# A change to a kernel

A Trainium2 kernel in Tile. Each change is traced through the code before it is run; then its result is given, and at the end why.

## The inputs

From the reference program:

~~~python
D_MODEL = 1024
BATCH = 1
SEQ = 256
DEPTH = 2
N_META = 16
BLOCK = 128
WINDOW = 128
RET_HEADS = 8
RET_QK_DIM = D_MODEL // 16
RET_V_DIM = D_MODEL // 8
ATT_Q_HEADS = 8
ATT_KV_HEADS = 2
ATT_GROUP = ATT_Q_HEADS // ATT_KV_HEADS
ATT_HEAD_DIM = D_MODEL // 16
ROPE_DIM = ATT_HEAD_DIM // 4
ROPE_THETA = 500000.0
XPOS_THETA = 10000.0
D_FF = 4 * D_MODEL
EPS = 1e-6
NEG_INF = -1e30
RET_QK = RET_HEADS * RET_QK_DIM
RET_V = RET_HEADS * RET_V_DIM
ATT_Q = ATT_Q_HEADS * ATT_HEAD_DIM
ATT_KV = ATT_KV_HEADS * ATT_HEAD_DIM
SPLITS = (RET_QK, RET_QK, RET_V, RET_V, ATT_Q, ATT_KV, ATT_KV, D_MODEL, D_MODEL)
D_IN = sum(SPLITS)
kernel_name = "hybrid_retention_swa_gated_encoder"
_drawn_inputs = setup_inputs
def setup_inputs(seed: int = 0) -> dict:
    key = jax.random.key(seed)
    ks = jax.random.split(key, 14)
    f = jnp.float32
    nrm = lambda k, shape, s: jax.random.normal(k, shape, f) * s
    heads = np.arange(RET_HEADS)
    base = np.log(-np.log(1.0 - 2.0 ** (-5.0 - heads))).astype(np.float32)
    return {
        "x": nrm(ks[0], (BATCH, SEQ, D_MODEL), 1.0),
        "meta_tokens": nrm(ks[1], (N_META, D_MODEL), 1.0),
        "w_in": nrm(ks[2], (DEPTH, D_MODEL, D_IN), D_MODEL ** -0.5),
        "w_ret_o": nrm(ks[3], (DEPTH, RET_V, D_MODEL), RET_V ** -0.5),
        "w_att_o": nrm(ks[4], (DEPTH, ATT_Q, D_MODEL), ATT_Q ** -0.5),
        "w_mix_o": nrm(ks[5], (DEPTH, D_MODEL, D_MODEL), D_MODEL ** -0.5),
        "w_ff1": nrm(ks[6], (DEPTH, D_MODEL, D_FF), D_MODEL ** -0.5),
        "w_ff2": nrm(ks[7], (DEPTH, D_FF, D_MODEL), D_FF ** -0.5),
        "norm_mix_pre": 1.0 + nrm(ks[8], (DEPTH, D_MODEL), 0.02),
        "norm_mix_post": 1.0 + nrm(ks[9], (DEPTH, D_MODEL), 0.02),
        "norm_ff_pre": 1.0 + nrm(ks[10], (DEPTH, D_MODEL), 0.02),
        "norm_ff_post": 1.0 + nrm(ks[11], (DEPTH, D_MODEL), 0.02),
        "ret_decay": jnp.asarray(base)[None, None, :] + nrm(ks[12], (DEPTH, 2, RET_HEADS), 0.05),
        "attn_sink": nrm(ks[13], (DEPTH, ATT_Q_HEADS), 0.5),
    }
def setup_inputs(seed=0):
    import zlib
    import numpy as np
    out = dict(_drawn_inputs(seed))
    spreads = {}
    factors = {'norm_ff_pre': 2.819, 'norm_ff_post': 3.083, 'attn_sink': 8.0, 'norm_mix_post': 2.899}
    for name, (base, spread) in spreads.items():
        noise = np.random.default_rng([zlib.crc32(name.encode()), seed]).standard_normal(out[name].shape)
        drawn = base * np.exp(spread * noise) if base else spread * noise
        out[name] = __import__('jax').numpy.asarray(drawn.astype(out[name].dtype))
    for name, factor in factors.items():
        out[name] = (out[name] * factor).astype(out[name].dtype)
    return out
~~~

## The kernel

This version passes the check below.

~~~python
from contextlib import ExitStack
import numpy as np
import concourse.bass as bass
import concourse.tile as tile
from concourse import mybir
from concourse._compat import with_exitstack
F32 = mybir.dt.float32
F32R = mybir.dt.float32r
F16 = mybir.dt.float16
BF16 = mybir.dt.bfloat16
AF = mybir.ActivationFunctionType
ALU = mybir.AluOpType
PSUM = bass.MemoryType.PSUM
P = 128
D = 1024
KD = D // P
SEQ = 256
NM = 16
T = SEQ + NM
DEPTH = 2
WIN = 128
FF = 4 * D
KF = FF // P
UNITS = 46 + 4 + 8 + 8 + 32 + 32
TW = 400
LAG = 4
F = [8, 9, 6, 6, 2, 7, 2, 5, 4]
BEHIND = 4
SUM = 8
LAG0 = 4
WARM = 10
MATS = ["eye", "cen", "o1024", "o128", "blk"]
@with_exitstack
def encoder(ctx: ExitStack, tc: tile.TileContext, order, w, h_in, gains, dec, decm, sink, sinkm, tabs, mats, esel, masks, rel, relm, grow, out):
    nc = tc.nc
    V, A, PE = nc.vector, nc.scalar, nc.tensor
    mul, add, sub, mn = ALU.mult, ALU.add, ALU.subtract, ALU.min
    def pool(name, bufs=1, **kw):
        return ctx.enter_context(tc.tile_pool(name=name, bufs=bufs, **kw))
    const = pool("const")
    big = pool("big")
    ring = pool("ring", 4)
    one = pool("one")
    two = pool("two", 2)
    four = pool("four", 4)
    psum = pool("psum", space=PSUM)
    BANKS = {"a": 3, "s": 2, "t": 2, "o": 1}
    turn = [0]
    def slot(i, name, shape=(KD, T), dt=F32):
        return big.tile([P] + list(shape), dt, tag=f"b{i}", name=name)
    def rows(t):
        return [t[:, k] for k in range(t.shape[1])]
    def half(i, name, dt=F32):
        return rows(slot(i, name, (4, T), dt))
    def bank(tag, shape=None):
        t = psum.tile([P, 512], F32, tag=tag, name="ps_" + tag, bufs=BANKS[tag])
        if shape is None:
            return t
        n = int(np.prod(shape))
        v = t[:, :n]
        if len(shape) == 2:
            v = v.rearrange("p (a b) -> p a b", a=shape[0])
        elif len(shape) == 3:
            v = v.rearrange("p (a b c) -> p a b c", a=shape[0], b=shape[1])
        return v
    def wide():
        turn[0] += 1
        return "asatats"[turn[0] % 7]
    def f(t):
        return t.bitcast(F32)
    def stt(o, a, s, b, op0=mul, op1=mul):
        V.scalar_tensor_tensor(out=o, in0=a, scalar=s, in1=b, op0=op0, op1=op1)
    def split(xh, xl, x):
        A.activation(xh, x, AF.Copy)
        V.tensor_tensor(out=xl, in0=x, in1=f(xh), op=sub)
    def load(ap, dt=F32, name=None):
        t = const.tile(list(ap.shape), dt, name=name)
        nc.sync.dma_start(t, ap)
        return t
    count = {"load": 0}
    raws = []
    held = {}
    rounded = []
    def fetch(parts=1):
        i = count["load"]
        count["load"] += 1
        raw = ring.tile([P, D], F32, tag="raw", name="raw", bufs=3)
        n = D // parts
        cuts = [slice(j * n, (j + 1) * n) for j in range(parts)]
        raws.append((raw, cuts))
        for c in cuts:
            nc.sync.dma_start(raw[:, c], w[i][:, c])
            yield
    def unit(*name):
        i = len(order)
        order.append(name)
        if not raws:
            list(fetch())
        raw, cuts = raws.pop(0)
        wh = ring.tile([P, D], F32R, tag="wh", name="wh")
        wl = ring.tile([P, D], F32R, tag="wl", name="wl")
        for c in cuts:
            if i in held:
                with tc.issue_after(held[i]):
                    A.activation(wh[:, c], raw[:, c], AF.Copy)
            else:
                rounded.append(A.activation(wh[:, c], raw[:, c], AF.Copy).ins)
            V.tensor_tensor(out=wl[:, c], in0=raw[:, c], in1=f(wh[:, c]), op=sub)
        return wh, wl
    def mm3(ps, ah, al, bh, bl, first=True, last=True):
        PE.matmul(ps, ah, bh, start=first, stop=False)
        PE.matmul(ps, ah, bl, start=False, stop=False)
        return PE.matmul(ps, al, bh, start=False, stop=last)
    deferred = []
    def flush():
        while deferred:
            deferred.pop(0)()
    def product(x, c0, tag, *name):
        wh, wl = unit(*name)
        ps = bank(tag, [T])
        for k in range(KD):
            sl = slice(k * P, (k + 1) * P)
            ins = mm3(ps[:, c0:], wh[:, sl], wl[:, sl], x[0][:, k, c0:], x[1][:, k, c0:], k == 0, k == KD - 1)
            if k == LAG and deferred:
                with tc.issue_after(ins.ins):
                    flush()
            yield ins, ps
    def proj(x, c0, tag, *name):
        for _, ps in product(x, c0, tag, *name):
            pass
        return ps
    def newton(y1, x, e, y, w2):
        sq = A.activation(w2, y, AF.Square)
        if e:
            stt(w2, x, e, w2, op0=add)
        else:
            V.tensor_tensor(out=w2, in0=x, in1=w2, op=mul)
        if y1 is not None:
            stt(y1, w2, 3.0, y, op0=sub)
        return sq
    idle = const.tile([P, P], F32, name="idle")
    V.memset(idle, 0.0)
    def warm(n):
        ps = bank("t", [P])
        for _ in range(n):
            tc.keep_in_program_order(PE.matmul(ps, idle, idle, start=True, stop=True))
    def mean(parts, c0):
        ms = bank("o", [T])
        for i, p in enumerate(parts):
            PE.matmul(ms[:, c0:], mat["o1024"], p[:, c0:], start=i == 0, stop=i == len(parts) - 1)
        return ms
    def rsqrt(y1, ms, c0):
        y = two.tile([P, T], F32, tag="t1", name="y")
        w2 = two.tile([P, T], F32, tag="t2", name="w2")
        A.activation(y[:, c0:], ms[:, c0:], AF.Ln)
        A.activation(y[:, c0:], y[:, c0:], AF.Exp, scale=-0.5)
        return y, w2, newton(None if y1 is None else y1[:, c0:], ms[:, c0:], 0.0, y[:, c0:], w2[:, c0:])
    warm(WARM)
    h = const.tile([P, KD, T], F32, name="h")
    g = const.tile([P, DEPTH, 4, KD], F32, name="g")
    heads = [slot(5 + i, "leads", (2, D)) for i in range(2)]
    leads = [heads[j // 2][:, j % 2] for j in range(4)]
    def lead_in(queue, j, c):
        c = slice(512 * c, 512 * c + 512)
        queue.dma_start(leads[j][:, c], w[j][:, c])
    lead_in(nc.scalar, 0, 0)
    nc.sync.dma_start(g, gains)
    nc.sync.dma_start(h[:, 0], h_in[:, 0])
    lead_in(nc.scalar, 0, 1)
    A.preload_act_table_set("natural_log_exp_and_others")
    nc.sync.dma_start(h[:, 1], h_in[:, 1])
    for j in range(1, 4):
        lead_in(nc.sync, j, 0)
        nc.sync.dma_start(h[:, 2 * j:2 * j + 2], h_in[:, 2 * j:2 * j + 2])
        lead_in(nc.sync, j, 1)
    count["load"] = 4
    for _ in range(3):
        list(fetch())
    eps = const.tile([P, 1], F32, name="eps")
    V.memset(eps, 1e-6)
    def square(src, c0):
        sq = two.tile([P, T], F32, tag="sq", name="sq", bufs=3)
        A.activation(sq[:, c0:], src, AF.Square)
        return sq
    def enter(l, n, c0, update):
        x = slot(0, "uh", dt=F32R), slot(1, "ul", dt=F32R)
        ss = one.tile([P, T], F32, tag="ss", name="ss")
        lag = KD if n else LAG0
        def accumulate(k):
            sq = square(h[:, k, c0:], c0)
            if k == 0:
                V.tensor_scalar(out=ss[:, c0:], in0=sq[:, c0:], scalar1=8e-6, scalar2=None, op0=add)
            else:
                V.tensor_tensor(out=ss[:, c0:], in0=ss[:, c0:], in1=sq[:, c0:], op=add)
        for k in range(KD):
            if update:
                update(k)
            gk = g[:, l, n, k:k + 1]
            A.activation(x[0][:, k, c0:], h[:, k, c0:], AF.Copy, scale=gk)
            stt(x[1][:, k, c0:], h[:, k, c0:], gk, f(x[0][:, k, c0:]), op1=sub)
            if k >= lag:
                accumulate(k - lag)
        if update and n == 0:
            for k in range(KD - lag, KD):
                accumulate(k)
        return x, ss, accumulate
    def lead():
        x = slot(0, "uh", dt=F32R), slot(1, "ul", dt=F32R)
        s8 = slot(7, "s8")
        ss = one.tile([P, T], F32, tag="ss", name="ss")
        ps = [bank("asas"[m], [T]) for m in range(4)]
        behind = {}
        def put(e, method, *args, **kw):
            if e in behind:
                with tc.issue_after(behind[e]):
                    ins = method(*args, **kw)
            else:
                ins = method(*args, **kw)
            behind[e] = ins.ins
        def squares(j):
            put("A", A.activation, s8[:, 2 * j:2 * j + 2], h[:, 2 * j:2 * j + 2], AF.Square)
        def add_squares(j):
            put("V", V.scalar_tensor_tensor, out=s8[:, 0:2], in0=s8[:, 0:2], scalar=4e-6 if j == 1 else 0.0, in1=s8[:, 2 * j:2 * j + 2], op0=add, op1=add)
        for k in range(KD):
            j, c = k // 2, slice(k % 2 * 512, k % 2 * 512 + 512)
            if k % 2 == 0:
                order.append(("lead", j))
                wh = ring.tile([P, D], F32R, tag="wh", name="wh")
                wl = ring.tile([P, D], F32R, tag="wl", name="wl")
            gk = g[:, 0, 0, k:k + 1]
            put("A", A.activation, wh[:, c], leads[j][:, c], AF.Copy)
            put("A", A.activation, x[0][:, k], h[:, k], AF.Copy, scale=gk)
            put("V", V.scalar_tensor_tensor, out=x[1][:, k], in0=h[:, k], scalar=gk, in1=f(x[0][:, k]), op0=mul, op1=sub)
            put("V", V.tensor_tensor, out=wl[:, c], in0=leads[j][:, c], in1=f(wh[:, c]), op=sub)
            if k in (3, 5, 7):
                squares((k - 3) // 2)
            if k in (6, 7):
                add_squares(k - 5)
            for m in range(4):
                o = k % 2 * 512 + m * P
                mm3(ps[m], wh[:, o:o + P], wl[:, o:o + P], x[0][:, k], x[1][:, k], k == 0, k == KD - 1)
        squares(3)
        add_squares(3)
        put("V", V.tensor_tensor, out=ss, in0=s8[:, 0], in1=s8[:, 1], op=add)
        return x, ss, ps
    def leave(l, n, c0, products, init=None):
        yg = slot(4, "yg")
        ss = one.tile([P, T], F32, tag="ss", name="ss2")
        for m, ps in products:
            sq = square(ps[:, c0:], c0)
            A.activation(yg[:, m, c0:], ps[:, c0:], AF.Copy, scale=g[:, l, n, m:m + 1])
            if m == 0 and init is None:
                V.tensor_scalar(out=ss[:, c0:], in0=sq[:, c0:], scalar1=8e-6, scalar2=None, op0=add)
            elif m < KD - 1:
                V.tensor_tensor(out=ss[:, c0:], in0=(init if m == 0 else ss)[:, c0:], in1=sq[:, c0:], op=add)
        y1 = one.tile([P, T], F32, tag="rb", name="y1")
        ms = mean([ss, sq], c0)
        warm(10)
        y, w2, sq = rsqrt(None, ms, c0)
        held[len(order) + 3] = sq.ins
        def update(k):
            yk = yg[:, k, c0:]
            if k == 0:
                V.tensor_tensor(out=yk, in0=yk, in1=y[:, c0:], op=mul)
                stt(yk, w2[:, c0:], 3.0, yk, op0=sub)
                stt(h[:, k, c0:], yk, -0.5, h[:, k, c0:], op1=add)
                stt(y1[:, c0:], w2[:, c0:], 3.0, y[:, c0:], op0=sub)
            else:
                stt(yk, yk, -0.5, y1[:, c0:])
                V.tensor_tensor(out=h[:, k, c0:], in0=h[:, k, c0:], in1=yk, op=add)
        return update
    mat = {}
    def zeros(shape, name, dt=F32):
        t = const.tile(shape, dt, name=name)
        nc.gpsimd.memset(f(t) if dt == F32R else t, 0.0)
        return t
    kblk = [zeros([P, 4, 4, 32], f"kblk{i}", F32R) for i in range(3)]
    vblk = zeros([P, 4, 32], "vblk")
    kal = zeros([P, 2, T], "kal", F32R)
    ql1 = zeros([P, 4, T], "ql1", F32R)
    lows, odds = slice(64, 128), (slice(32, 64), slice(96, 128))
    def fourfold(x):
        return x.unsqueeze(1).to_broadcast([x.shape[0], 4, 16])
    def late_constants():
        es_sb = load(esel, name="esel")
        mask = load(masks, BF16, name="mask")
        rel_sb = load(rel, F16, name="rel")
        relm_sb = load(relm, F16, name="relm")
        sk = load(sink, name="sk")
        skm = load(sinkm, name="skm")
        de = load(dec, name="de")
        dem = load(decm, name="dem")
        A.activation(de, de, AF.Exp)
        A.activation(dem, dem, AF.Exp)
        for x in (de, dem):
            V.tensor_scalar(out=x, in0=x, scalar1=-1.0, scalar2=None, op0=mul)
        skn = const.tile(list(sk.shape), F32, name="skn")
        skmn = const.tile(list(skm.shape), F32, name="skmn")
        V.tensor_scalar(out=skn, in0=sk, scalar1=-1.0, scalar2=None, op0=mul)
        V.tensor_scalar(out=skmn, in0=skm, scalar1=-1.0, scalar2=None, op0=mul)
        return es_sb, mask, rel_sb, relm_sb, skn, skmn, de, dem
    XOR16 = [i ^ 16 for i in range(32)]
    XOR8 = [i ^ 8 for i in range(32)]
    for l in range(DEPTH):
        c0 = 16 * l
        if l == 0:
            u, ss, early = lead()
        else:
            u, ss, _ = enter(l, 0, 0, update)
            early = [proj(u, 0, "asas"[i], "v_r", i) for i in range(4)]
        if l == 0:
            mat_sb = load(mats, name="mats")
            mat.update((n, mat_sb[:, i]) for i, n in enumerate(MATS))
        tab = one.tile([P, 4, T], F32, tag="tab", name="tab")
        nc.sync.dma_start(tab, tabs)
        rb = one.tile([P, T], F32, tag="rb", name="rb")
        *_, sq = rsqrt(rb, mean([ss], 0), 0)
        if l == 0:
            held[len(order) + 2] = sq.ins
        early.append(proj(u, 0, "a", "v_r", 4))
        def rotated(ps, base, perm, cc):
            sl = slice(cc, T)
            t1 = two.tile([P, T], F32, tag="t1", name="t1")
            t2 = two.tile([P, T], F32, tag="t2", name="t2")
            V.tensor_tensor(out=t1[:, sl], in0=ps[:, sl], in1=tab[:, base + 1, sl], op=mul)
            V.stream_shuffle(t2[:, sl], t1[:, sl], perm)
            V.tensor_tensor(out=t1[:, sl], in0=ps[:, sl], in1=tab[:, base, sl], op=mul)
            V.tensor_tensor(out=t2[:, sl], in0=t1[:, sl], in1=t2[:, sl], op=add)
            return t2
        pads = slot("10a", "pads", (896,))
        vtm = pads[:, 0:512].rearrange("p (a c k) -> p a c k", a=4, c=4)
        va_pad = [pads[:, 512:704], pads[:, 704:896]]
        V.memset(pads, 0.0)
        vr = slot(2, "vr", (2, D))
        vm = one.tile([P, 8, P], F32R, tag="vm", name="vm")
        if l == 0:
            cst = late_constants()
            m0 = slot(7, "m0", (2176,))
            qblk, pm, pmblk, pmt, ka0 = (m0[:, a:b] for a, b in ((0, 512), (512, 784), (784, 1296), (1296, 1552), (1552, 1824)))
            V.memset(qblk, 0.0)
        es_sb, mask, rel_sb, relm_sb, skn, skmn, de, dem = cst
        ka = [one.tile([P, T], F32R, tag=f"ka{i}", name="ka") for i in range(2)]
        halves = slice(0, 64), slice(64, 128)
        qa = slot(8, "qa", (2, 4, T), F32R)
        vat = one.tile([P, T], F32, tag="vat", name="vat")
        tpv = {}
        def value_r(hh):
            q, m = hh // 4, hh % 4
            if m == 0:
                tpv[q] = bank("s", [4, P]), [bank("t") for _ in range(2)]
            tpm, tps = tpv[q]
            vt = two.tile([P, T], F32, tag="t1", name="vt")
            stt(vt, early.pop(0) if early else proj(u, 0, "a", "v_r", hh), -0.5, rb)
            mine = vtm[:, m]
            V.tensor_copy(mine[:, :, 16 * (m % 2):16 * (m % 2) + 16], fourfold(vt[:, 0:16]))
            def centre():
                PE.matmul(tpm[:, m], mine, mat["cen"], start=True, stop=True)
                for c in range(2):
                    PE.matmul(tps[c][:, m * P:(m + 1) * P], vt[:, 16 + c * P:16 + (c + 1) * P], mat["cen"], start=True, stop=True)
                if m == 3:
                    for c in range(2):
                        A.activation(vr[:, c, q * 512:(q + 1) * 512], tps[c], AF.Copy)
                    A.activation(vm[:, 4 * q:4 * q + 4], tpm, AF.Copy)
                    for r in odds:
                        low = vm[r, 4 * q:4 * q + 4]
                        V.tensor_tensor(out=low, in0=tpm[r], in1=f(low), op=sub)
            deferred.append(centre)
            if early:
                flush()
        def key_a():
            r = rotated(proj(u, 0, "a", "k_a", 0), 2, XOR8, 0)
            for a in range(2):
                for b in range(2):
                    A.activation(ka[a][halves[b]], r[halves[a]], AF.Copy)
            for a in range(2):
                V.tensor_tensor(out=kal[halves[a], a], in0=r[halves[a]], in1=f(ka[a][halves[a]]), op=sub)
            if l == 0:
                V.tensor_copy(ka0, r)
        def query_a(t):
            r = rotated(proj(u, c0, "a", "q_a", t), 2, XOR8, c0)
            for a in range(2):
                hi, lo = halves[a], halves[1 - a]
                A.activation(qa[hi, a, t, c0:], r[hi, c0:], AF.Copy, scale=-0.125)
                stt(qa[lo, a, t, c0:], r[hi, c0:], -0.125, f(qa[hi, a, t, c0:]), op1=sub)
            if l == 0:
                for gg in range(2):
                    rows = slice(64 * gg, 64 * gg + 64)
                    o = P * t + 32 * t + 16 * gg
                    V.tensor_scalar(out=qblk[rows, o:o + 16], in0=r[rows, 0:16], scalar1=-0.125, scalar2=None, op0=mul)
        for hh in range(5):
            value_r(hh)
            if hh in (2, 3):
                stt(tab[:, hh], tab[:, hh], -0.5, rb)
        key_a()
        for i in range(3):
            value_r(5 + i)
            query_a(i)
        stt(vat, proj(u, 0, "a", "v_a", 0), -0.5, rb)
        query_a(3)
        for i in range(2):
            stt(tab[:, i], tab[:, i], -0.5, rb)
        vmp = one.tile([P, P], F32R, tag="vmp", name="vmp")
        for gg in range(2):
            V.tensor_copy(vblk[64 * gg:64 * gg + 64, :, 16 * gg:16 * gg + 16], fourfold(vat[64 * gg:64 * gg + 64, 0:16]))
        tp = bank("t")
        for c in range(2):
            PE.transpose(tp[:, c * P:(c + 1) * P], vat[:, 16 + c * P:16 + (c + 1) * P], mat["eye"])
        PE.transpose(tp[:, 256:384], vblk, mat["eye"])
        for c in range(2):
            V.tensor_copy(va_pad[c].rearrange("p (a b) -> p a b", a=3)[:, 0::2], tp[:, c * P:(c + 1) * P].rearrange("p (a b) -> p a b", a=2))
        V.tensor_copy(vmp, tp[:, 256:384])
        for r in odds:
            V.tensor_tensor(out=vmp[r], in0=tp[r, 256:384], in1=f(vmp[r]), op=sub)
        qk = [slot(3 + i, "qk", (2, 4, T), F32R) if i == 0 else slot(9, "qkl", (2, 4, T), F32R) for i in range(2)]
        ao = slot(5, "ao", (2, 4, T), F32R)
        ql = slot("10b", "ql", (4, T), F32R), ql1
        nc.gpsimd.memset(f(ql[0][halves[1]]), 0.0)
        gt = slot(4, "gt")
        thr = slot(6, "thr")
        gate = {"g_r": rows(gt), "gate_r": rows(thr)}
        queue = []
        for t in range(4):
            queue += [("q_r", t), ("g_r", 2 * t), ("k_r", t), ("g_r", 2 * t + 1)]
        queue += [(n, m) for n in ("gate_r", "gate_a") for m in range(KD)]
        current = []
        anchor = [None]
        def finish(name, i, ps):
            if name in gate:
                if i == len(gate[name]):
                    gate[name] += half("10b", "tha")
                stt(gate[name][i][:, c0:], ps[:, c0:], -0.5, rb[:, c0:])
            else:
                j, cc = (0, c0) if name == "q_r" else (1, 0)
                r = rotated(ps, 0, XOR16, cc)
                for a in range(2):
                    hi, lo = halves[a], halves[1 - a]
                    x = qk[j][hi, a, i, cc:]
                    A.activation(x, r[hi, cc:], AF.Copy)
                    if j:
                        V.tensor_tensor(out=qk[1][lo, a, i, cc:], in0=r[hi, cc:], in1=f(x), op=sub)
                        V.tensor_copy(kblk[a][:, i, :, 16 * a:16 * a + 16], fourfold(f(qk[1][:, a, i, 0:16])))
                        V.tensor_copy(kblk[2][hi, i, :, 16 * a:16 * a + 16], fourfold(f(x[:, 0:16])))
                    else:
                        A.activation(qk[0][lo, a, i, cc:], r[hi, cc:], AF.Copy)
                        V.tensor_tensor(out=ql[a][hi, i, cc:], in0=r[hi, cc:], in1=f(x), op=sub)
        def fill(n):
            for _ in range(n):
                if not current:
                    if not queue:
                        return
                    name, i = queue.pop(0)
                    cc = 0 if name == "k_r" else c0
                    current.append((name, i, product(u, cc, "a", name, i), [0]))
                name, i, gen, done = current[0]
                ins, ps = next(gen)
                anchor[0] = ins.ins
                done[0] += 1
                if done[0] == KD:
                    list(gen)
                    current.pop()
                    finish(name, i, ps)
        def behind():
            return tc.issue_after(anchor[0])
        def softmax(ps, mk, sn, rs):
            m1 = four.tile([P, 1], F32, tag="m1", name="m1")
            sm = four.tile([P, 1], F32, tag="sm", name="sm")
            ex = two.tile([P, T + 1], F32, tag="tt", name="ex")
            A.activation(ps[:, T:T + 1], sn, AF.Copy)
            V.tensor_tensor_reduce(out=ps[:, :T], in0=ps[:, :T], in1=mk, scale=1.0, scalar=sn, op0=add, op1=mn, accum_out=m1)
            A.activation(ex, ps[:, :T + 1], AF.Exp, scale=-1.0, bias=m1, accum_out=sm)
            V.reciprocal(rs, sm)
            return ex
        if l == 0:
            ps = bank("s")
            for t in range(4):
                PE.matmul(ps[:, :T], qblk[:, t * P:(t + 1) * P], ka0, start=t == 0, stop=t == 3)
            rs = four.tile([P, 1], F32, tag="rs", name="rs")
            ex = softmax(ps, mask[:, 2], skmn[:, l:l + 1], rs)
            V.tensor_scalar(out=pm, in0=ex[:, :T], scalar1=rs, scalar2=None, op0=mul)
            for c in range(4):
                V.tensor_tensor(
                    out=pmblk.rearrange("p (t c g k) -> p t c g k", t=4, c=4, g=2)[:, :, c],
                    in0=mat["blk"].rearrange("p (t g k) -> p t g k", t=4, g=2),
                    in1=pm[:, 0:16].unsqueeze(1).unsqueeze(1).to_broadcast([P, 4, 2, 16]),
                    op=mul,
                )
            tp = bank("t", [2, P])
            for c in range(2):
                PE.transpose(tp[:, c], pm[:, 16 + c * P:16 + (c + 1) * P], mat["eye"])
            V.tensor_copy(pmt.rearrange("p (a b) -> p a b", a=2), tp)
        pmk, pns, pts = {}, {}, {}
        def score(hh):
            t, gg = hh // 2, hh % 2
            if gg == 0:
                pmk[t] = two.tile([P, 2, 4, 32], F32, tag="pmk", name="pmk")
            pns[hh] = []
            for it in range(2):
                ps = bank("s")
                sl = slice(16 + it * P, 16 + (it + 1) * P)
                PE.matmul(ps[:, :T], qa[:, gg, t, sl], ka[gg], start=True, stop=False)
                PE.matmul(ps[:, :T], qa[:, gg, t, sl], kal[:, gg], start=False, stop=True)
                rs = four.tile([P, 1], F32, tag="rs", name="rs")
                ex = softmax(ps, mask[:, it], skn[:, l, hh:hh + 1], rs)
                V.tensor_scalar(out=pmk[t][:, it, :, 16 * gg:16 * gg + 16], in0=fourfold(ex[:, 0:16]), scalar1=rs, scalar2=None, op0=mul)
                pn = four.tile([P, SEQ], F32, tag="sd", name="pn")
                A.activation(pn, ex[:, 16:T], AF.Copy, scale=rs)
                pns[hh].append(pn)
        def turned(hh):
            tp = bank("t", [2, 2, P])
            for it in range(2):
                for c in range(2):
                    PE.transpose(tp[:, c, it], pns[hh][it][:, c * P:(c + 1) * P], mat["eye"])
            pt = four.tile([P, 2, T], F32, tag="pt", name="pt", bufs=3)
            A.activation(pt[:, :, 16:].rearrange("p c (i q) -> p c i q", i=2), tp, AF.Copy)
            if l == 0:
                V.tensor_copy(pt[:, :, 0:16], pmt.rearrange("p (a b) -> p a b", a=2)[:, :, 16 * hh:16 * hh + 16])
            pts[hh] = pt
            if hh % 2:
                t = hh // 2
                tp = bank("t", [T])
                for it in range(2):
                    PE.transpose(tp[:, 16 + it * P:16 + (it + 1) * P], pmk[t][:, it], mat["eye"])
                if l == 0:
                    PE.matmul(tp[:, 0:16], pmblk[:, P * t:P * t + P], es_sb, start=True, stop=True)
                ptm = two.tile([P, T], F32R, tag="tb", name="ptm")
                A.activation(ptm[:, c0:], tp[:, c0:], AF.Copy)
                V.tensor_tensor(out=ptm[lows, c0:], in0=tp[lows, c0:], in1=f(ptm[lows, c0:]), op=sub)
                pmk[t] = ptm
        def attended(t):
            po = bank("o", [T])
            for gg in range(2):
                for c in range(2):
                    PE.matmul(po[:, c0:], va_pad[c][:, 64 * gg:64 * gg + P], pts[2 * t + gg][:, c, c0:], start=gg == 0 and c == 0, stop=False)
            PE.matmul(po[:, c0:], vmp, pmk[t][:, c0:], start=False, stop=True)
            A.activation(ao[:, 0, t, c0:], po[:, c0:], AF.Copy)
            V.tensor_tensor(out=ao[:, 1, t, c0:], in0=po[:, c0:], in1=f(ao[:, 0, t, c0:]), op=sub)
        if l:
            fill(F[8])
            with behind():
                score(0)
        else:
            score(0)
        fill(F[0])
        for hh in range(8):
            with behind():
                if hh < 7:
                    score(hh + 1)
                turned(hh)
            fill(F[1])
            if hh % 2:
                with behind():
                    attended(hh // 2)
            fill(F[2])
        while current or len(queue) > 16:
            fill(1)
        tg = slot(8, "tg")
        A.activation(tg[:, :, c0:], gt[:, :, c0:], AF.Tanh, scale=0.5)
        tc.keep_in_program_order(A.preload_act_table_set("natural_log_exp_and_others"))
        tha = gate["gate_a"] = half("10a", "tha")
        tm = one.tile([P, 4, T], F32R, tag="tab", name="tm")
        def meta(t):
            x = two.tile([P, T], F32, tag="t1", name="tmx")
            A.activation(x[:, c0:], relm_sb[:, 0, c0:], AF.Exp, scale=dem[:, l, 0, t:t + 1])
            if c0 == 0:
                tb = two.tile([P, P], F32, tag="tb", name="tb")
                A.activation(tb[:, :16], relm_sb[:, 1, :16], AF.Exp, scale=dem[:, l, 1, t:t + 1])
                V.tensor_tensor(out=x[:, :16], in0=x[:, :16], in1=tb[:, :16], op=mul)
            ps = bank("s", [T])
            for i, q in enumerate((qk[0][:, 0, t], qk[0][:, 1, t], ql[0][:, t], ql[1][:, t])):
                PE.matmul(ps[:, c0:], kblk[min(i, 2)][:, t], q[:, c0:], start=i == 0, stop=i == 3)
            stt(x[:, c0:], ps[:, c0:], 0.125, x[:, c0:])
            A.activation(tm[:, t, c0:], x[:, c0:], AF.Copy)
            V.tensor_tensor(out=tm[lows, t, c0:], in0=x[lows, c0:], in1=f(tm[lows, t, c0:]), op=sub)
        sds, pos, pvs = {}, {}, {}
        def similar(hh):
            gg, t = hh % 2, hh // 2
            tt = two.tile([P, TW], F32, tag="tt", name="tt")
            tb = two.tile([P, P], F32, tag="tb", name="tb")
            A.activation(tt[:, 144:], rel_sb[:, 0, 144:], AF.Exp, scale=de[:, l, 0, hh:hh + 1])
            A.activation(tt[:, :144], rel_sb[:, 1, :144], AF.Exp, scale=de[:, l, 1, hh:hh + 1])
            A.activation(tb, rel_sb[:, 1, 144:144 + P], AF.Exp, scale=de[:, l, 1, hh:hh + 1])
            V.tensor_tensor(out=tt[:, 144:144 + P], in0=tt[:, 144:144 + P], in1=tb, op=mul)
            sds[hh] = []
            for c in range(2):
                ps = bank("s")
                sl = slice(16 + c * P, 16 + (c + 1) * P)
                PE.matmul(ps[:, c0:T], qk[1][:, gg, t, sl], qk[0][:, gg, t, c0:], start=True, stop=False)
                PE.matmul(ps[:, c0:T], qk[1][:, gg, t, sl], ql[gg][:, t, c0:], start=False, stop=True)
                sd = four.tile([P, T], F32, tag="sd", name="sd")
                o = c0 + P - P * c
                stt(sd[:, c0:], ps[:, c0:T], 0.125, tt[:, o:o + T - c0])
                sds[hh].append(sd)
        def retained(hh):
            t = hh // 2
            po = pos[hh] = bank("ot"[hh % 2], [T])
            for c in range(2):
                PE.matmul(po[:, c0:], vr[:, c, hh * P:(hh + 1) * P], sds[hh][c][:, c0:], start=c == 0, stop=False)
            PE.matmul(po[:, c0:], vm[:, hh], tm[:, t, c0:], start=False, stop=True)
            pvs[hh] = square(po[:, c0:], c0)
        def normed(hh):
            pv = bank("t", [T])
            PE.matmul(pv[:, c0:], mat["o128"], pvs[hh][:, c0:], start=True, stop=True)
            y = two.tile([P, T], F32, tag="t1", name="vy")
            w2 = two.tile([P, T], F32, tag="t2", name="vw")
            A.activation(y[:, c0:], pv[:, c0:], AF.Ln, bias=eps)
            last = A.activation(y[:, c0:], y[:, c0:], AF.Exp, scale=-0.5)
            newton(w2[:, c0:], pv[:, c0:], 1e-6, y[:, c0:], w2[:, c0:])
            stt(w2[:, c0:], w2[:, c0:], -0.25, gt[:, hh, c0:])
            V.tensor_tensor(out=w2[:, c0:], in0=pos[hh][:, c0:], in1=w2[:, c0:], op=mul)
            split(rh[:, hh, c0:], rl[:, hh, c0:], w2[:, c0:])
            return last
        similar(0)
        fill(F[3])
        with behind():
            meta(0)
        fill(F[4])
        for hh in range(8):
            with behind():
                if hh < 7:
                    similar(hh + 1)
                retained(hh)
            fill(F[7])
            if hh == 0:
                for m in range(KD):
                    stt(gt[:, m, c0:], tg[:, m, c0:], 1.0, gt[:, m, c0:], op0=add)
                rh, rl = slot(7, "rh", dt=F32R), slot(8, "rl", dt=F32R)
            if hh % 2 and hh < 7:
                with behind():
                    meta((hh + 1) // 2)
            fill(F[6])
            with behind():
                last = normed(hh)
            fill(F[5])
        while queue or current:
            fill(1)
        with tc.issue_after(last.ins):
            A.activation(thr[:, :, c0:], thr[:, :, c0:], AF.Tanh, scale=0.5)
            for x in tha:
                A.activation(x[:, c0:], x[:, c0:], AF.Tanh, scale=0.5)
        tc.keep_in_program_order(A.preload_act_table_set("natural_log_exp_and_others"))
        for m2 in range(4):
            wh, wl = unit("att_o", m2)
            for i in range(2):
                m = 2 * m2 + i
                ps = bank(wide(), [T])
                for k in range(4):
                    sl = slice((4 * i + k) * P, (4 * i + k + 1) * P)
                    mm3(ps[:, c0:], wh[:, sl], wl[:, sl], ao[:, 0, k, c0:], ao[:, 1, k, c0:], k == 0, k == 3)
                stt(tha[m][:, c0:], tha[m][:, c0:], 1.0, ps[:, c0:], op0=add)
        z = slot(2, "zh", dt=F32R), slot(3, "zl", dt=F32R)
        for m in range(KD):
            ps = proj((rh, rl), c0, wide(), "ret_o", m)
            stt(thr[:, m, c0:], thr[:, m, c0:], 1.0, ps[:, c0:], op0=add)
            V.tensor_tensor(out=tha[m][:, c0:], in0=tha[m][:, c0:], in1=thr[:, m, c0:], op=add)
            A.activation(z[0][:, m, c0:], tha[m][:, c0:], AF.Copy, scale=0.5)
            stt(z[1][:, m, c0:], tha[m][:, c0:], 0.5, f(z[0][:, m, c0:]), op1=sub)
        def mixed():
            pair = [product(z, c0, wide(), "mix", m) for m in range(2)]
            for p in pair:
                for _ in range(KD - 1):
                    next(p)
            for m in range(KD):
                *_, (_, ps) = pair[m] if m < 2 else product(z, c0, wide(), "mix", m)
                yield m, ps
        update = leave(l, 1, c0, mixed())
        u, ss, accumulate = enter(l, 2, c0, update)
        fs, behind = [], []
        def squared(ps, fh, fl):
            t1 = two.tile([P, T], F32, tag="t1", name="ft")
            t2 = two.tile([P, T], F32, tag="t2", name="ft2")
            A.activation(t1[:, c0:], ps[:, c0:], AF.Relu)
            A.activation(t2[:, c0:], t1[:, c0:], AF.Square)
            split(fh, fl, t2[:, c0:])
        for m in range(KF):
            if m % KD == 0:
                a, b = ((5, 7), (8, 9), (6, 10), (2, 3))[m // KD]
                fs.append((rows(slot(a, "fh", dt=F32R)), half("10a", "fl", F32R) + half("10b", "fl", F32R) if b == 10 else rows(slot(b, "fl", dt=F32R))))
            ps = proj(u, c0, wide(), "ff1", m)
            if l == 0 and 0 <= m - SUM < KD:
                accumulate(m - SUM)
            if l == 0 and m == SUM + KD:
                e2 = one.tile([P, T], F32, tag="rb", name="e2")
                A.activation(e2, mean([ss], c0), AF.Square, scale=8e-6 ** 0.5)
            behind.append((ps, fs[-1][0][m % KD][:, c0:], fs[-1][1][m % KD][:, c0:]))
            if len(behind) > BEHIND:
                squared(*behind.pop(0))
        while behind:
            squared(*behind.pop(0))
        if l == 0:
            def ff2():
                for m in range(KD):
                    ps = bank(wide(), [T])
                    for q in range(4):
                        wh, wl = unit("ff2", m, q)
                        for k in range(KD):
                            sl = slice(k * P, (k + 1) * P)
                            mm3(ps[:, c0:], wh[:, sl], wl[:, sl], fs[q][0][k][:, c0:], fs[q][1][k][:, c0:], q == 0 and k == 0, q == 3 and k == KD - 1)
                    yield m, ps
            update = leave(l, 3, c0, ff2(), e2)
    ht = slot(4, "ht", (2, D))
    for i in range(2):
        for j in range(2):
            tp = bank(wide(), [4, P])
            for k in range(4):
                PE.transpose(tp[:, k], h[:, 4 * j + k, NM + i * P:NM + (i + 1) * P], mat["eye"])
            A.activation(ht[:, i, j * 512:(j + 1) * 512].rearrange("p (a b) -> p a b", a=4), tp, AF.Copy)
    yt = slot(0, "yt", (2, D))
    gj = slot(1, "gj", (2, D))
    gr, junk = gj[:, 0], gj[:, 1]
    nc.sync.dma_start(gr, grow)
    hs = const.tile([P, 2], F32, name="hs")
    for i in range(2):
        A.activation(junk, ht[:, i], AF.Square, accum_out=hs[:, i:i + 1])
    V.tensor_scalar(out=hs, in0=hs, scalar1=1.0 / D, scalar2=1e-6, op0=mul, op1=add)
    ex2 = const.tile([P, 2], F32, name="ex2")
    stt(ex2, hs, 1e-6, hs)
    ysum = const.tile([P, 2, 2], F32, name="ysum")
    yr = const.tile([P, 2], F32, name="yr")
    def scaled(i):
        x = four.tile([P, 1], F32, tag="x", name="x")
        y = four.tile([P, 1], F32, tag="y", name="y")
        e, s = ex2[:, i:i + 1], ysum[:, i, 1:2]
        A.activation(y, s, AF.Ln, bias=e, scale=1.0 / D)
        A.activation(y, y, AF.Exp, scale=-0.5)
        stt(x, s, 1.0 / D, e, op1=add)
        V.tensor_scalar(out=x, in0=x, scalar1=y, scalar2=y, op0=mul, op1=mul)
        stt(yr[:, i:i + 1], x, 3.0, y, op0=sub)
    for j in range(2):
        pss = [bank(wide()) for _ in range(2)]
        def half(i, uu, wh, wl):
            for k in range(2):
                kk = 2 * uu + k
                sl = slice(k * 512, (k + 1) * 512)
                tk = slice(NM + i * P, NM + (i + 1) * P)
                xh, xl = (fs[kk // KD][b][kk % KD][:, tk] for b in range(2))
                PE.matmul(pss[i], xh, wh[:, sl], start=kk == 0, stop=False)
                PE.matmul(pss[i], xh, wl[:, sl], start=False, stop=False)
                PE.matmul(pss[i], xl, wh[:, sl], start=False, stop=kk == KF - 1)
        late = []
        for uu in range(KF // 2):
            wu = unit("ff2t", j, uu)
            half(0, uu, *wu)
            if j == 1 and uu >= KF // 2 - 3:
                late.append((uu, wu))
            else:
                half(1, uu, *wu)
        for uu, wu in late:
            half(1, uu, *wu)
        for i in range(2):
            sl = slice(j * 512, (j + 1) * 512)
            A.activation(junk[:, :512], pss[i], AF.Square, accum_out=ysum[:, i, j:j + 1])
            if j == 0:
                stt(ex2[:, i:i + 1], ysum[:, i, 0:1], 1.0 / D, ex2[:, i:i + 1], op1=add)
            else:
                scaled(i)
            stt(yt[:, i, sl], pss[i], -0.5, gr[:, sl])
    for i in range(2):
        for a, b in ((0, 512), (512, 768), (768, 1024)) if i else ((0, 512), (512, 1024)):
            sl = slice(a, b)
            stt(yt[:, i, sl], yt[:, i, sl], yr[:, i:i + 1], ht[:, i, sl], op1=add)
            (nc.scalar if i and a == 512 else nc.sync).dma_start(out[i * P:(i + 1) * P, sl], yt[:, i, sl])
def _shape_constants():
    f4 = np.float32
    pos = np.arange(T).astype(f4)
    def cs(theta, rot):
        fr = np.power(f4(theta), -np.arange(0, rot, 2, dtype=f4) / f4(rot)).astype(f4)
        ang = (pos[:, None] * fr[None, :]).astype(f4)
        return np.cos(ang).astype(f4).T, np.sin(ang).astype(f4).T
    tabs = np.zeros((P, 4, T), f4)
    c, s = cs(10000.0, 64)
    for hb in range(2):
        for half in range(2):
            b = 64 * hb + 32 * half
            fr = slice(16 * half, 16 * half + 16)
            tabs[b:b + 16, 0] = c[fr]
            tabs[b + 16:b + 32, 0] = c[fr]
            tabs[b:b + 16, 1] = s[fr]
            tabs[b + 16:b + 32, 1] = -s[fr]
    c, s = cs(500000.0, 16)
    tabs[:, 2] = 1.0
    for hb in range(2):
        b = 64 * hb
        tabs[b:b + 8, 2] = c
        tabs[b + 8:b + 16, 2] = c
        tabs[b:b + 8, 3] = s
        tabs[b + 8:b + 16, 3] = -s
    eye = np.eye(P, dtype=f4)
    mats = np.stack([
        eye,
        eye - f4(1.0 / P),
        np.full((P, P), 1.0 / D, f4),
        np.full((P, P), 1.0 / P, f4),
        np.kron(np.eye(8, dtype=f4), np.ones((16, 16), f4)),
    ], axis=1)
    esel = np.tile(np.eye(16, dtype=f4), (8, 1))
    key = np.arange(T)
    masks = np.zeros((P, 3, T), f4)
    qpos = np.stack([NM + np.arange(P), NM + P + np.arange(P), np.tile(np.arange(16), 8)], 1)
    ok = (key[None, None, :] < NM) | (np.abs(qpos[:, :, None] - key[None, None, :]) <= WIN)
    masks[~ok] = 1e30
    masks = masks.astype(mybir.dt.np(BF16))
    r = np.arange(TW)[None, :] - 144 - np.arange(P)[:, None]
    rel = np.stack([np.maximum(r, 0), np.maximum(-r, 0)], 1).astype(np.float16)
    r = np.arange(T)[None, :] - np.tile(np.arange(16), 8)[:, None]
    relm = np.stack([np.maximum(r, 0), np.maximum(-r, 0)], 1).astype(np.float16)
    return dict(tabs=tabs, mats=mats, esel=esel, masks=masks, rel=rel, relm=relm)
def _weights(order, w_in, w_ret_o, w_att_o, w_mix_o, w_ff1, w_ff2):
    perm = np.concatenate([np.arange(0, 16), np.arange(32, 48), np.arange(16, 32), np.arange(48, 64)])
    rp = (64 * np.arange(8)[:, None] + perm[None, :]).reshape(-1)
    heads = np.stack([np.arange(4), np.arange(4) + 4], 1).reshape(-1)
    ap = (64 * heads[:, None] + np.arange(64)[None, :]).reshape(-1)
    def tiles(a):
        kk, n = a.shape
        return a.reshape(kk // P, P, n // P, P).transpose(2, 1, 0, 3).reshape(-1, P, kk)
    layers = []
    for l in range(DEPTH):
        names = ["q_r", "k_r", "v_r", "g_r", "q_a", "k_a", "v_a", "gate_r", "gate_a"]
        src = dict(zip(names, np.split(w_in[l], np.cumsum([512, 512, 1024, 1024, 512, 128, 128, 1024]), axis=1)))
        src["q_r"], src["k_r"], src["q_a"] = src["q_r"][:, rp], src["k_r"][:, rp], src["q_a"][:, ap]
        src |= {"ret_o": w_ret_o[l], "mix": w_mix_o[l], "ff1": w_ff1[l]}
        src = {n: tiles(x) for n, x in src.items()}
        src["lead"] = src["v_r"][:4].reshape(4, P, 4, 2, P).transpose(2, 1, 3, 0, 4).reshape(4, P, D)
        src["att_o"] = tiles(w_att_o[l][ap]).reshape(4, 2, P, 512).transpose(0, 2, 1, 3).reshape(4, P, D)
        src["ff2"] = tiles(w_ff2[l]).reshape(8, P, 4, D).transpose(0, 2, 1, 3)
        src["ff2t"] = w_ff2[l].reshape(16, 2, P, 2, 512).transpose(3, 0, 2, 1, 4).reshape(2, 16, P, D)
        layers.append(src)
    return np.stack([layers[i // UNITS][name][tuple(at)] for i, (name, *at) in enumerate(order)])
def kernel(**inputs):
    import concourse.bacc as _bacc
    from concourse.bass_utils import run_bass_kernel_spmd as _run
    a = {k: np.asarray(v) for k, v in inputs.items()}
    hcat = np.concatenate([a["meta_tokens"], a["x"][0]], axis=0)
    gains = np.stack([a["norm_mix_pre"], a["norm_mix_post"], a["norm_ff_pre"], a["norm_ff_post"]], 1)
    heads = np.stack([np.arange(4), np.arange(4) + 4], 1).reshape(-1)
    sink = a["attn_sink"][:, heads]
    dec = a["ret_decay"]
    arrays = {
        "h_in": hcat.reshape(T, KD, P).transpose(2, 1, 0),
        "gains": gains.reshape(DEPTH, 4, KD, P).transpose(3, 0, 1, 2),
        "dec": np.broadcast_to(dec[None], (P, DEPTH, 2, 8)),
        "decm": np.tile(np.repeat(dec.reshape(DEPTH, 2, 4, 2).transpose(3, 0, 1, 2), 16, axis=0), (4, 1, 1, 1)),
        "sink": np.broadcast_to(sink[None], (P, DEPTH, 8)),
        "sinkm": np.repeat(sink.T, 16, axis=0),
    }
    arrays |= _shape_constants()
    arrays["grow"] = np.broadcast_to(a["norm_ff_post"][DEPTH - 1][None], (P, D))
    nc = _bacc.Bacc("TRN2", target_bir_lowering=False, num_devices=1)
    args = [nc.dram_tensor("in_w", (DEPTH * UNITS, P, D), F32, kind="ExternalInput").ap()]
    feed = {}
    for n, x in arrays.items():
        x = feed[f"in_{n}"] = np.ascontiguousarray(x)
        args.append(nc.dram_tensor(f"in_{n}", x.shape, mybir.dt.from_np(x.dtype), kind="ExternalInput").ap())
    args.append(nc.dram_tensor("out_0", (SEQ, D), F32, kind="ExternalOutput").ap())
    order = []
    with tile.TileContext(nc) as tc:
        encoder(tc, order, *args)
    feed["in_w"] = _weights(order, a["w_in"], a["w_ret_o"], a["w_att_o"], a["w_mix_o"], a["w_ff1"], a["w_ff2"])
    r = _run(nc, [feed], core_ids=[0])
    return r.results[0]["out_0"].reshape(1, SEQ, D)
~~~

## The check

Each version is built for the chip and then run in the instruction-level simulator with its race detector on. The run must end, and the outputs must be finite and agree with the reference within bounds. A version can fail by a data race, a semaphore race, a deadlock, NaN or inf, wrong values, a read of memory that it has not written, or a refusal by the build. The simulator fills memory that was never written with NaN and refuses most reads of bytes that still belong to an earlier tile. Tile gives a tile its slot at its first write; tiles of one tag take their slots in the order in which the code first writes them, while other ready work may be reordered; a deadlock over slots is found when the kernel is built.

## Change 1, to the kernel above

~~~diff
--- before.py
+++ after.py
@@ -33,7 +33,7 @@
 @with_exitstack
 def encoder(ctx: ExitStack, tc: tile.TileContext, order, w, h_in, gains, dec, decm, sink, sinkm, tabs, mats, esel, masks, rel, relm, grow, out):
     nc = tc.nc
-    V, A, PE = nc.vector, nc.scalar, nc.tensor
+    V, A, PE, G = nc.vector, nc.scalar, nc.tensor, nc.gpsimd
     mul, add, sub, mn = ALU.mult, ALU.add, ALU.subtract, ALU.min
     def pool(name, bufs=1, **kw):
         return ctx.enter_context(tc.tile_pool(name=name, bufs=bufs, **kw))
@@ -318,6 +318,8 @@
         if l == 0:
             held[len(order) + 2] = sq.ins
         early.append(proj(u, 0, "a", "v_r", 4))
+        if l == 0:
+            early.append(proj(u, 0, "t", "v_r", 5))
         def rotated(ps, base, perm, cc):
             sl = slice(cc, T)
             t1 = two.tile([P, T], F32, tag="t1", name="t1")
@@ -327,9 +329,9 @@
             V.tensor_tensor(out=t1[:, sl], in0=ps[:, sl], in1=tab[:, base, sl], op=mul)
             V.tensor_tensor(out=t2[:, sl], in0=t1[:, sl], in1=t2[:, sl], op=add)
             return t2
-        pads = slot("10a", "pads", (896,))
+        pads = slot("10a", "pads", (768,))
         vtm = pads[:, 0:512].rearrange("p (a c k) -> p a c k", a=4, c=4)
-        va_pad = [pads[:, 512:704], pads[:, 704:896]]
+        va = [pads[:, 512 + P * c:512 + P * (c + 1)].rearrange("p (a b) -> p a b", a=2) for c in range(2)]
         V.memset(pads, 0.0)
         vr = slot(2, "vr", (2, D))
         vm = one.tile([P, 8, P], F32R, tag="vm", name="vm")
@@ -352,7 +354,7 @@
             vt = two.tile([P, T], F32, tag="t1", name="vt")
             stt(vt, early.pop(0) if early else proj(u, 0, "a", "v_r", hh), -0.5, rb)
             mine = vtm[:, m]
-            V.tensor_copy(mine[:, :, 16 * (m % 2):16 * (m % 2) + 16], fourfold(vt[:, 0:16]))
+            G.tensor_copy(mine[:, :, 16 * (m % 2):16 * (m % 2) + 16], fourfold(vt[:, 0:16]))
             def centre():
                 PE.matmul(tpm[:, m], mine, mat["cen"], start=True, stop=True)
                 for c in range(2):
@@ -386,7 +388,7 @@
                 for gg in range(2):
                     rows = slice(64 * gg, 64 * gg + 64)
                     o = P * t + 32 * t + 16 * gg
-                    V.tensor_scalar(out=qblk[rows, o:o + 16], in0=r[rows, 0:16], scalar1=-0.125, scalar2=None, op0=mul)
+                    G.tensor_scalar(out=qblk[rows, o:o + 16], in0=r[rows, 0:16], scalar1=-0.125, scalar2=None, op0=mul)
         for hh in range(5):
             value_r(hh)
             if hh in (2, 3):
@@ -401,13 +403,13 @@
             stt(tab[:, i], tab[:, i], -0.5, rb)
         vmp = one.tile([P, P], F32R, tag="vmp", name="vmp")
         for gg in range(2):
-            V.tensor_copy(vblk[64 * gg:64 * gg + 64, :, 16 * gg:16 * gg + 16], fourfold(vat[64 * gg:64 * gg + 64, 0:16]))
+            G.tensor_copy(vblk[64 * gg:64 * gg + 64, :, 16 * gg:16 * gg + 16], fourfold(vat[64 * gg:64 * gg + 64, 0:16]))
         tp = bank("t")
         for c in range(2):
             PE.transpose(tp[:, c * P:(c + 1) * P], vat[:, 16 + c * P:16 + (c + 1) * P], mat["eye"])
         PE.transpose(tp[:, 256:384], vblk, mat["eye"])
         for c in range(2):
-            V.tensor_copy(va_pad[c].rearrange("p (a b) -> p a b", a=3)[:, 0::2], tp[:, c * P:(c + 1) * P].rearrange("p (a b) -> p a b", a=2))
+            V.tensor_copy(va[c], tp[:, c * P:(c + 1) * P].rearrange("p (a b) -> p a b", a=2))
         V.tensor_copy(vmp, tp[:, 256:384])
         for r in odds:
             V.tensor_tensor(out=vmp[r], in0=tp[r, 256:384], in1=f(vmp[r]), op=sub)
@@ -438,8 +440,8 @@
                     A.activation(x, r[hi, cc:], AF.Copy)
                     if j:
                         V.tensor_tensor(out=qk[1][lo, a, i, cc:], in0=r[hi, cc:], in1=f(x), op=sub)
-                        V.tensor_copy(kblk[a][:, i, :, 16 * a:16 * a + 16], fourfold(f(qk[1][:, a, i, 0:16])))
-                        V.tensor_copy(kblk[2][hi, i, :, 16 * a:16 * a + 16], fourfold(f(x[:, 0:16])))
+                        G.tensor_copy(kblk[a][:, i, :, 16 * a:16 * a + 16], fourfold(f(qk[1][:, a, i, 0:16])))
+                        G.tensor_copy(kblk[2][hi, i, :, 16 * a:16 * a + 16], fourfold(f(x[:, 0:16])))
                     else:
                         A.activation(qk[0][lo, a, i, cc:], r[hi, cc:], AF.Copy)
                         V.tensor_tensor(out=ql[a][hi, i, cc:], in0=r[hi, cc:], in1=f(x), op=sub)
@@ -501,7 +503,7 @@
                 PE.matmul(ps[:, :T], qa[:, gg, t, sl], kal[:, gg], start=False, stop=True)
                 rs = four.tile([P, 1], F32, tag="rs", name="rs")
                 ex = softmax(ps, mask[:, it], skn[:, l, hh:hh + 1], rs)
-                V.tensor_scalar(out=pmk[t][:, it, :, 16 * gg:16 * gg + 16], in0=fourfold(ex[:, 0:16]), scalar1=rs, scalar2=None, op0=mul)
+                G.tensor_scalar(out=pmk[t][:, it, :, 16 * gg:16 * gg + 16], in0=fourfold(ex[:, 0:16]), scalar1=rs, scalar2=None, op0=mul)
                 pn = four.tile([P, SEQ], F32, tag="sd", name="pn")
                 A.activation(pn, ex[:, 16:T], AF.Copy, scale=rs)
                 pns[hh].append(pn)
@@ -513,7 +515,7 @@
             pt = four.tile([P, 2, T], F32, tag="pt", name="pt", bufs=3)
             A.activation(pt[:, :, 16:].rearrange("p c (i q) -> p c i q", i=2), tp, AF.Copy)
             if l == 0:
-                V.tensor_copy(pt[:, :, 0:16], pmt.rearrange("p (a b) -> p a b", a=2)[:, :, 16 * hh:16 * hh + 16])
+                G.tensor_copy(pt[:, :, 0:16], pmt.rearrange("p (a b) -> p a b", a=2)[:, :, 16 * hh:16 * hh + 16])
             pts[hh] = pt
             if hh % 2:
                 t = hh // 2
@@ -528,9 +530,9 @@
                 pmk[t] = ptm
         def attended(t):
             po = bank("o", [T])
-            for gg in range(2):
-                for c in range(2):
-                    PE.matmul(po[:, c0:], va_pad[c][:, 64 * gg:64 * gg + P], pts[2 * t + gg][:, c, c0:], start=gg == 0 and c == 0, stop=False)
+            for c in range(2):
+                for gg in range(2):
+                    PE.matmul(po[halves[gg], c0:], va[c][:, gg], pts[2 * t + gg][:, c, c0:], start=c == 0, stop=False)
             PE.matmul(po[:, c0:], vmp, pmk[t][:, c0:], start=False, stop=True)
             A.activation(ao[:, 0, t, c0:], po[:, c0:], AF.Copy)
             V.tensor_tensor(out=ao[:, 1, t, c0:], in0=po[:, c0:], in1=f(ao[:, 0, t, c0:]), op=sub)
~~~

### Trace

1. The hunks, in order.
- Alias `G = nc.gpsimd`.
- At `l == 0`, `early.append(proj(u, 0, "t", "v_r", 5))`: one more PSUM bank of tag "t" (2 slots), one more weight unit taken early.
- `pads` shrinks from 896 to 768 columns; `va_pad` becomes `va`, two [P, 2, 64] views.
- `value_r`: the 16-column broadcast copy into `vtm` goes to G.
- `query_a`: the `qblk` write goes to G.
- `vblk` copies go to G; `va[c]` gets a dense evacuation from `tp`.
- `finish`: `kblk` copies go to G.
- `score`: the `pmk` write, with pointer scalar `rs`, goes to G.
- `turned`: `pt[:, :, 0:16]` goes to G.
- `attended`: one 64-partition matmul per (c, gg) into half of bank "o".

2. Operands of the G instructions. The Trainium skill's PSUM page states that GpSimd has no access to PSUM. Sources: `vt` (two, tag t1), `r` (the `t2` from `rotated`), `vat` (one), `qk[1]` and `x` (a slice of `qk`), `ex` (two, tag tt), `pmt` (a view of slot 7). Destinations: `pads`, `m0`, `vblk`, `kblk`, `pmk`, `pt`. All are SBUF tiles; `rs` is SBUF too. No new operand sits in PSUM, so the hunks give no refusal on this ground. Each access is of a tile in Tile, so the cross-engine waits are generated from the accesses.

3. The `va` views. Columns 512 to 640 and 640 to 768 end at 768, the new size. Writer: `V.tensor_copy(va[c], tp[...])` with 2 × 64 columns on each side. Reader: `va[c][:, gg]`, [128, 64]. Every byte read is written. No reader of the name `va_pad` is left in the printed code.

4. `attended`. Could the two halves disturb each other's accumulation? With c=0, gg=0 writes partitions 0-63 with start, which clears quadrants 0 and 1 of the bank; gg=1 writes 64-127 with start, clearing quadrants 2 and 3. The c=1 pair adds to each. Then `vmp` adds across all 128 with start=False, onto set bits in all four quadrants. The old padded form put head 0's product in rows 0-63 and head 1's in 64-127 with zeros elsewhere; the sums match. Closed by the per-quadrant clearing.

5. The weight order. At l=0 `lead` appends 4 names, so `held[len(order) + 2]` is `held[6]`. Units: index 4 is v_r 4, 5 is now v_r 5, 6 is k_a (previously 5 was k_a and 6 was v_r 5). `order` is recorded by the same call, so `_weights` follows. `held[6]` now delays the rounding of k_a, which nothing earlier on `sq`'s path reads. Values stay aligned.

6. The bank of tag "t" for v_r 5. Question: who else needs tag "t" before this bank is read? `BANKS` gives t: 2. The `warm(WARM)` bank comes first and is freed after its last matmul. `mean` uses "o". So `early[5]` takes one slot, call it T0, at its first matmul (k=0), and keeps it until its last reader.

7. Its reader is `stt(vt, early.pop(0) if early else ..., -0.5, rb)`. `early` holds v_r 0, 1, 2, 3, 4, 5 in that order, so trip hh=5 pops v_r 5. Trips hh=0 to 4 pop the others. T0 is released only after the stt of hh=5.

8. Trip hh=0: m == 0, so `tpv[0] = bank("s", [4, P]), [bank("t") for _ in range(2)]`. After the pop five entries remain, so `if early: flush()` emits `centre` at once. It writes `tpm[:, 0]`, then `tps[0][:, 0:128]` and `tps[1][:, 0:128]`, both reading `vt` of hh=0. First writes of tag "t" in code order: early[5], tps[0], tps[1]. tps[0] takes T1. tps[1] finds T0 held by early[5] and T1 held by tps[0], which is open until the `vr` copy at m == 3. It must wait for T0.

9. Could T0 come free while that matmul waits? The stt of hh=5 needs a `vt` slot. `vt` is `two.tile(..., tag="t1")`, 2 slots. Trip 0 takes one, trip 1 the other (the `y` of `rsqrt` is released once `rb` is formed). Trip 2 needs the slot of vt(0). vt(0) is read by the hh=0 `centre` matmul into `tps[1]`, which is the waiting one. So vt(2) is not written, and vt(3), vt(4), the t1 of `key_a` and vt(5) follow it in tag order.

10. The ring, with names: tps[1] first write waits on the release of early[5]; that waits on stt hh=5 into vt(5); vt(5) lies behind vt(2) in tag t1; vt(2) waits on the release of vt(0); vt(0) waits on the matmul into tps[1]. The ring is closed.

11. Does a reordering open it? Tags are first written in code order, so tps[1] cannot pass early[5], and vt(5) cannot pass vt(2). The ring uses only these orders and data dependencies.

12. Compare tag "s" in the unchanged text, since `lead` also holds both "s" banks when `tpm` wants one. Those are early[1] and early[3]. `tpm` needs early[1] freed by the stt of hh=1, which uses the second t1 slot and does not need `centre` of hh=0. That ring does not close, because hh=1 is within the 2-slot reach of t1; hh=5 is not.

13. Tag "a" at l=0: early[0], early[2] and v_r 4 fill 3 slots; `key_a`'s bank comes after early[0] is popped. No new demand there.

14. Layer 1: `early` holds 5 entries with tags a, s, a, s, a; the "t" line is skipped. The fault is confined to l=0, which is scheduled first.

15. Remaining moved writes: the `kblk` copies go to zeroed tiles whose memset is also on G; `qblk` gets its zeros from `V.memset(qblk, 0.0)`. Each has tracked accesses, and the values match those of the V forms. No finite error shows.

16. Weighing: the slot ring in tags "t" and "t1" at layer 0 holds on every schedule and is met while Tile allots slots, before any simulation. The other hunks trace clean. The forecast is a deadlock over slots, found at the build.

Verdict before the run: it deadlocks (chance of passing: 4 in 100).

### Result

The version deadlocked.

~~~text
DeadlockException: Deadlock detected!
Tile vt_401 (needed by I-402, InstTensorScalarPtr from kernel.py::72) is waiting for a slot of tag 't1' of pool 'two' (bufs=2); all of that tag's slots are held by vt_389, vt_395.
Tile ps_t_388 (needed by I-394, InstMatmult from kernel.py::361) is waiting for a slot of tag 't' of pool 'psum' (bufs=2); all of that tag's slots are held by ps_t_327, ps_t_387.
Tile ps_a_480 (needed by I-481, InstMatmult from kernel.py::111) is waiting for a slot of tag 'a' of pool 'psum' (bufs=3); all of that tag's slots are held by ps_a_134, ps_a_298, ps_a_433.
Tile wh_636 (needed by I-638, InstActivation from kernel.py::107) is waiting for a slot of tag 'wh' (without tag= or offset=, a tile's tag is its name) of pool 'ring' (bufs=4); all of that tag's slots are held by wh_476, wh_523, wh_556, wh_603.
Tile raw_832 (needed by I-833, InstDMACopy from kernel.py::92) is waiting for a slot of tag 'raw' (without tag= or offset=, a tile's tag is its name) of pool 'ring' (bufs=3); all of that tag's slots are held by raw_634, raw_685, raw_717.
If the tiles on a line above must be live at the same time, raise bufs= for their tag or give some of them another tag.
  line 857, in kernel: with tile.TileContext(nc) as tc:
~~~

## Trying a fix

Steps 8 to 10 found this ring: ps_t_327 is the bank of v_r 5 and ps_t_387 is tps[0], so ps_t_388 waits; vt_389 and vt_395 block vt_401. The line `early.append(proj(u, 0, "t", "v_r", 5))` needs a tag idle until trip 5: "o".

~~~diff
--- before.py
+++ after.py
@@ -320,5 +320,5 @@
         early.append(proj(u, 0, "a", "v_r", 4))
         if l == 0:
-            early.append(proj(u, 0, "t", "v_r", 5))
+            early.append(proj(u, 0, "o", "v_r", 5))
         def rotated(ps, base, perm, cc):
             sl = slice(cc, T)
~~~

The bank of `mean` in tag "o" is released by the `rsqrt` chain, which does not need v_r 5. The next user of "o" is `attended(0)`, long after trip 5 reads the early bank, so both "t" slots serve `tps`. PSUM stays at eight banks. The remaining risk is a fault the deadlock hid: the Pool copies into float32r tiles or over Pool memsets, or the half-bank groups of `attended`. A pass is more likely. Chance of passing: 83 in 100.

The patched version passed the check.

The run confirms that moving v_r 5 to tag "o" cures the slot ring; the patched version was not run on a chip. The early product stays, but its first matmul now waits until `rsqrt` has released the bank of `mean`. Reading v_r 5 at once into an SBUF tile of its own was another place to mend. The Pool copies and half-bank `attended` passed in the same run; none is proven alone.

## Why change 1 failed

The deciding rule is in the check's text: a tile gets its slot at its first write, and tiles of one tag are first written in code order. The reader of an early bank must therefore not depend on a later first write that needs the slot of that bank.

In the kernel before change 1 the head 5 product was made inside `value_r(5)` in tag "a", so during heads 0 to 3 "t" held only the `tps` pair.

On a chip. The build stops while the instructions are being ordered, so no program exists and nothing reaches a chip.

The trace in hindsight. The forecast was right. Steps 7 to 10 decided it, and step 12 holds: early[1] is freed by head 1, within the two `t1` slots, and the message lists no tag "s".

The result bears out step 11: no reordering opened the ring. The failing build could not test the values of steps 3 to 5 and 15, since it stopped first. The patched version keeps those hunks and passed, which agrees with these steps without testing any hunk alone.

To carry over. When a product is made early into a PSUM tag, find its last reader in code order and list every first write in that tag and in the reader's output tag before it. If an intermediate write needs the slot still held, and the reader cannot run before that write, through data or through a slot (here the input `vt` holds a slot of the reader's output tag), the build deadlocks.
